# A change to a kernel

A Trainium2 kernel in Tile for eight cores. Each change is traced through the code before it is run; then its result is given, and at the end why.

## The inputs

From the reference program:

~~~python
D_MODEL = 1024
BATCH = 1
SEQ = 512
DEPTH = 2
CTX_LEN = 256
GRID_W = 64
N_POOL_GROUPS = 4
POOL_GROUP = 128
POOL_WIDTH = N_POOL_GROUPS * POOL_GROUP
POOL_WINDOWS = (2, 4, 8, 16)
GLA_HEADS = 4
GLA_DK = 64
GLA_DV = 128
GLA_KW = GLA_HEADS * GLA_DK
GLA_VW = GLA_HEADS * GLA_DV
GATE_RANK = 16
GATE_TAU = 16.0
CHUNK = 64
D_FF = 2816
N_MOD = 9
EPS = 1e-6
OFF_K = 0
OFF_V = OFF_K + GLA_KW
OFF_AF = OFF_V + GLA_VW
OFF_AB = OFF_AF + GATE_RANK
OFF_Q = OFF_AB + GATE_RANK
OFF_R = OFF_Q + GLA_KW
OFF_POOL = OFF_R + GLA_VW
OFF_GP = OFF_POOL + POOL_WIDTH
OFF_GG = OFF_GP + D_MODEL
IN_COLS = OFF_GG + D_MODEL
kernel_name = "hybrid_pool_gla_macaron_dit"
_drawn_inputs = setup_float32
def setup_float32(seed: int = 0) -> dict:
    key = jax.random.key(0)
    ks = jax.random.split(key, 24)
    f32 = jnp.float32
    L = DEPTH
    def nrm(k, shape, fan):
        return jax.random.normal(k, shape, f32) * (fan ** -0.5)
    def near_one(k, shape):
        return 1.0 + 0.02 * jax.random.normal(k, shape, f32)
    def small(k, shape, s):
        return s * jax.random.normal(k, shape, f32)
    return {
        "x": jax.random.normal(ks[0], (BATCH, SEQ, D_MODEL), f32),
        "c": jax.random.normal(ks[1], (BATCH, D_MODEL), f32),
        "ctx": jax.random.normal(ks[2], (BATCH, CTX_LEN, D_MODEL), f32),
        "c_ctx": jax.random.normal(ks[3], (D_MODEL,), f32),
        "w_mod": nrm(ks[4], (L, D_MODEL, N_MOD * D_MODEL), D_MODEL),
        "b_mod": small(ks[5], (L, N_MOD * D_MODEL), 0.02),
        "norm_w": near_one(ks[6], (L, 3, D_MODEL)),
        "ffn1_up": nrm(ks[7], (L, D_MODEL, 2 * D_FF), D_MODEL),
        "ffn1_down": nrm(ks[8], (L, D_FF, D_MODEL), D_FF),
        "w_in": nrm(ks[9], (L, D_MODEL, IN_COLS), D_MODEL),
        "w_af_up": nrm(ks[10], (L, GATE_RANK, GLA_KW), GATE_RANK),
        "b_af": small(ks[11], (L, GLA_KW), 0.1),
        "w_ab_up": nrm(ks[12], (L, GATE_RANK, GLA_KW), GATE_RANK),
        "b_ab": small(ks[13], (L, GLA_KW), 0.1),
        "gla_norm_w": near_one(ks[14], (L, GLA_DV)),
        "pool_w": nrm(ks[15], (L, N_POOL_GROUPS, POOL_GROUP, POOL_GROUP), POOL_GROUP),
        "pool_scale": near_one(ks[16], (L, POOL_WIDTH)),
        "w_br_pool": nrm(ks[17], (L, POOL_WIDTH, D_MODEL), POOL_WIDTH),
        "w_br_gla": nrm(ks[18], (L, GLA_VW, D_MODEL), GLA_VW),
        "w_out": nrm(ks[19], (L, D_MODEL, D_MODEL), D_MODEL),
        "ffn2_up": nrm(ks[20], (L, D_MODEL, 2 * D_FF), D_MODEL),
        "ffn2_down": nrm(ks[21], (L, D_FF, D_MODEL), D_FF),
        "final_norm_w": near_one(ks[22], (D_MODEL,)),
    }
def setup_float32(seed=0):
    import zlib
    import numpy as np
    out = dict(_drawn_inputs(seed))
    spreads = {}
    factors = {'b_af': 3.124, 'b_ab': 3.597, 'gla_norm_w': 8.0, 'pool_scale': 6.014, 'final_norm_w': 2.82}
    for name, (base, spread) in spreads.items():
        noise = np.random.default_rng([zlib.crc32(name.encode()), seed]).standard_normal(out[name].shape)
        drawn = base * np.exp(spread * noise) if base else spread * noise
        out[name] = __import__('jax').numpy.asarray(drawn.astype(out[name].dtype))
    for name, factor in factors.items():
        out[name] = (out[name] * factor).astype(out[name].dtype)
    return out
def setup_inputs():
    return {k: jnp.asarray(v).astype(jnp.bfloat16) for k, v in setup_float32(0).items()}
~~~

## The kernel

This version passes the check below. Parts that the changes do not touch are left out, as marked.

~~~python
import numpy as np
import ml_dtypes
from concourse import mybir
import concourse.bass as bass
G = [list(range(8))]
ACT = mybir.ActivationFunctionType
OP = mybir.AluOpType
BF = mybir.dt.bfloat16
F32 = mybir.dt.float32
I32 = mybir.dt.int32
U16 = mybir.dt.uint16
EPS = 1e-6
# ... lines 13 to 32 left out
        for half in range(2):
# ... lines 34 to 39 left out
def _const_mats():
    ident = np.eye(128, dtype=np.float32)
    ones = np.ones((128, 128), np.float32)
    sm = np.ones((128, 256), np.float32)
# ... lines 44 to 49 left out
def kernel(tc, ins, outs):
# ... lines 51 to 56 left out
    es = ExitStack()
    with es:
        cp = es.enter_context(tc.sbuf_pool(name="const", bufs=1))
        wp = es.enter_context(tc.sbuf_pool(name="wts", bufs=1))
        ap_ = es.enter_context(tc.sbuf_pool(name="act", bufs=2))
# ... lines 62 to 64 left out
        half = pid % 2
        lab = ["init"]
        def ps(shape, dt=F32, tag="mm", bufs=None):
            bufs = bufs or {"mm": 5, "sm": 3}[tag]
            return pb.tile(shape, dt, name=f"ph_{lab[0]}_", tag=tag, bufs=bufs)
        SYNC = mybir.DependencyInfo(mybir.DependencyClass.Sync, mybir.DependencyReason.DATA)
        NOSYNC = mybir.DependencyInfo(mybir.DependencyClass.NoSync, mybir.DependencyReason.DATA)
        def after(a, b, info=NOSYNC):
            tc.add_manual_dep(a.ins, b.ins.name, info, reason="order")
# ... lines 74 to 82 left out
        cm = cp.tile([128, 512], BF, name="cm")
        vraw = [cp.tile([128, 128], BF, name=f"vraw{l}") for l in range(2)]
        xin = cp.tile([96, 1024], BF, name="xin")
        wmod = [wp.tile([128, 9216], BF, name="wmod0", tag="wmod", bufs=1)]
# ... lines 87 to 99 left out
        craw = cp.tile([2, 128], BF, name="craw")
        sdma(out=cm[:], in_=cm_d[:, :])
        sdma(out=craw[0:1, :], in_=ins["c"][0:1, bass.ds(pid * 128, 128)])
        sdma(out=craw[1:2, :], in_=ins["c_ctx"][bass.ds(pid * 128, 128)].unsqueeze(0))
        dma(out=wmod[0][:, 0:2048], in_=ins["w_mod"][0, :, 0:2048])
        dma(out=xin[64:96, :], in_=ins["ctx"][0, bass.ds(pid * 32, 32), :])
        dma(out=xin[0:32, :], in_=ins["x"][0, bass.ds(pid * 32, 32), :])
        dma(out=xin[32:64, :], in_=ins["x"][0, bass.ds(pid * 32 + 256, 32), :])
        for l in range(2):
            nc.vector.memset(vraw[l][0:32, :], 0.0)
            nc.vector.memset(vraw[l][96:128, :], 0.0)
# ... lines 111 to 126 stand in the diff
            for o, n, s in ((0, 64, head * 64), (64, 32, None), (96, 64, 800 + head * 64), (160, 128, 1056 + head * 128),
                            (288, 128, 256 + head * 128), (416, 128, 1568 + head * 128),
                            (544, 128, 2080 + pid * 128), (672, 128, 3104 + pid * 128)):
                dma(out=wi[:, :, o:o + n], in_=src[:, :, 768:800] if s is None else src[:, :, bass.ds(s, n)])
            W[l]["wi"] = wi
            gw = wp.tile([128, 128], BF, name=f"gw{l}")
            nc.vector.memset(gw[64:96, :], 0.0)
            dma(out=gw[64:80, 0:64], in_=ins["w_af_up"][l, :, bass.ds(head * 64, 64)])
            dma(out=gw[80:96, 64:128], in_=ins["w_ab_up"][l, :, bass.ds(head * 64, 64)])
            W[l]["gw"] = gw
            pw = wp.tile([128, 128], BF, name=f"pw{l}")
            dma(out=pw[:], in_=ins["pool_w"][l, bass.ds(head, 1)].rearrange("o p q -> (o p) q"))
            W[l]["pw"] = pw
            wb = wp.tile([128, 2, 4, 128], BF, name=f"wb{l}")
            dma(out=wb[:, 0], in_=ins["w_br_gla"][l].rearrange("(h p) c -> p h c", p=128)[:, :, bass.ds(pid * 128, 128)])
            dma(out=wb[:, 1], in_=ins["w_br_pool"][l].rearrange("(h p) c -> p h c", p=128)[:, :, bass.ds(pid * 128, 128)])
            W[l]["wb"] = wb
# ... lines 144 to 152 stand in the diff
        dma(out=pm[:], in_=pm_d[bass.ds(pid, 1)].rearrange("o p c -> (o p) c"))
        amask = cp.tile([128, 256], U16, name="amask")
        dma(out=amask[:], in_=mk_d[:, :])
        load_ffn(0, 2)
        wmod.append(wp.tile([128, 9216], BF, name="wmod1", tag="wmod", bufs=1))
        for q in range(3):
            dma(out=wmod[1][:, q * 3072:(q + 1) * 3072], in_=ins["w_mod"][1, :, q * 3072:(q + 1) * 3072])
        load_ffn(1, 1)
# ... lines 161 to 168 left out
        def rsqrt(ms, n, nm):
            sh = ap_.tile([128, n], I32, name="rq_s" + nm)
            y = ap_.tile([128, n], F32, name="rq_y" + nm)
            t = ap_.tile([128, n], F32, name="rq_t" + nm)
            nc.vector.tensor_scalar(sh[:], ms.bitcast(I32), 1, None, OP.logical_shift_right)
            nc.vector.tensor_scalar(y[:].bitcast(I32), sh[:], -1.0, float(0x5F3759DF), OP.mult, OP.add)
            for _ in range(2):
                nc.vector.scalar_tensor_tensor(t[:], y[:], -0.5, y[:], OP.mult, OP.mult)
                nc.vector.tensor_tensor(t[:], t[:], ms, OP.mult)
                nc.vector.scalar_tensor_tensor(y[:], t[:], 1.5, y[:], OP.add, OP.mult)
# ... lines 179 to 209 stand in the diff
            nc.vector.tensor_tensor(t4[:, 0], t4[:, 0], t4[:, 1], OP.add)
            dst = modv[l][:].rearrange("p a f j -> p (a f) j")[:, f0:f1, :]
            nc.vector.tensor_tensor(dst, t4[:, 0].rearrange("p (f j) -> p f j", j=2),
                                    vec[l][:, 2 + f0:2 + f1].unsqueeze(2).to_broadcast([128, n, 2]), OP.add)
            for i in range(3):
                if f0 <= (3 * i + 1) * 8 < f1:
                    nc.vector.scalar_tensor_tensor(gsc[l][:, i], modv[l][:, 3 * i + 1], 1.0,
                                                   vec[l][:, 74 + 8 * i:82 + 8 * i].unsqueeze(2).to_broadcast([128, 8, 2]), OP.add, OP.mult)
# ... lines 218 to 266 stand in the diff
                for e in range(2):
                    fm = 2 * q + e
                    for k in range(nk):
                        nc.tensor.matmul(pt[:, e], lhsT=lhs(k, fm), rhs=rhs(k), start=k == 0, stop=k == nk - 1)
                    o = snd[:, :, fm, :]
                    i = pt[:, e].rearrange("p (r t) -> p r t", t=32)
                    g = modv[l][:, gi, fm, KIND[s]:KIND[s] + 1]
                    if e:
                        nc.vector.tensor_scalar(o, i, g, None, OP.mult)
# ... lines 276 to 289 stand in the diff
                pt = ps([128, 2, 256])
                for ab in range(2):
                    for fm in range(8):
                        nc.tensor.matmul(pt[0:M, ab], lhsT=up[:, fm, ab, m * 128:m * 128 + M], rhs=hT[:, fm, :], start=fm == 0, stop=fm == 7)
                sa = ap_.tile([128, 256], F32, name="sa")
# ... lines 295 to 308 stand in the diff
        class Mix:
            def __init__(self, nm, streams, l, h, full):
                self.nm, self.streams, self.l, self.h, self.full = nm, streams, l, h, full
                self.ns = ns = len(streams)
                self.nch = nch = 2 * ns
                self.own = 128 * ns
                def t(sh, dt, n):
                    return ap_.tile(sh, dt, name=n + nm, bufs=1)
                self.bcum = t([128, nch * 128], F32, "bcum")
                self.bm = t([128, 2, nch], F32, "bm")
                self.sl = t([128, 3, nch], F32, "sl")
                self.kt = t([128, nch * 128], BF, "kt")
# ... lines 321 to 327 stand in the diff
            wi, gw = W[l]["wi"], W[l]["gw"]
            h = hv[s]
            c0 = 2 * si
            L = f"{s}{l}prj"
            lab[0] = L
# ... lines 333 to 374 stand in the diff
            nc.vector.tensor_copy(sl[0:64, 0, fs], bm[0:64, 0, fs])
            nc.vector.tensor_copy(sl[64:128, 0, bsl], bm[64:128, 0, fs])
            nc.vector.tensor_scalar(sl[0:64, 1, fs], ch[0:64, :, 127], 1.0 / 16, None, OP.mult)
# ... lines 378 to 388 stand in the diff
                nc.tensor.transpose(pt[:], m.kt[:, c * 128:(c + 1) * 128], ident)
                nc.scalar.activation(m.ktT[:, c, :], pt[:], ACT.Copy)
            yield 0.15
            yield ("lat", 0.4)
            for c in range(c0, c0 + 2):
                lab[0] = L
                pkv = ps([128, 128], tag="sm")
                nc.tensor.matmul(pkv[:], lhsT=m.ktT[:, c, :], rhs=m.vu[:, c, 0:128], start=True, stop=True)
                rc = nch - 1 - c
# ... lines 398 to 400 left out
        def mix_states(m, s0):
            nch = m.nch
            m.st = [s0]
            for s in range(nch):
# ... lines 405 to 408 left out
                nc.vector.scalar_tensor_tensor(n[:], m.st[s][:], m.sl[:, 1, s:s + 1], m.kvs[:, s, :], OP.mult, OP.add)
                m.st.append(n)
        def mix_own(m):
            nm, l, ns, nch, own, h = m.nm, m.l, m.ns, m.nch, m.own, m.h
            wi = W[l]["wi"]
            L = f"{nm}{l}own"
            lab[0] = L
            m.snd = ap_.tile([128, 2, own], BF, name="gs" + nm, bufs=1)
            pp_ = ps([128, own])
# ... lines 418 to 424 stand in the diff
            pr = ps([128, ns, 128])
# ... lines 426 to 433 stand in the diff
            nc.tensor.matmul(py[:], lhsT=W[l]["pw"][:], rhs=pbf[:], start=True, stop=True)
            nc.vector.tensor_scalar(m.snd[:, 1], py[:], vec[l][:, 99:100], None, OP.mult)
# ... lines 436 to 456 stand in the diff
                for i in range(ns):
# ... lines 458 to 470 stand in the diff
            yield ("lat", 1.5)
            lab[0] = L
            po = ps([128, ns, 128])
            for i in range(ns):
# ... lines 475 to 488 stand in the diff
            yield ("lat", 2.0)
            lab[0] = L
            pt = ps([128, ns, 128], BF, tag="sm")
            for i in range(ns):
                nc.tensor.transpose(pt[:, i], og[:, i], ident)
            nc.scalar.activation(m.snd[:, 0], pt[:].rearrange("p i t -> p (i t)"), ACT.Copy, scale=vec[l][:, 98:99])
            m.rcv = ap_.tile([128, 8, 2, own], BF, name="gr" + nm, bufs=1)
            exch(m.rcv[:].rearrange("p r a t -> p r (a t)"), m.snd[:].rearrange("p a t -> p (a t)"), AG, nm)
            yield 0.1
            yield ("lat", 4.0 if ns == 2 else 3.0)
        tgs = {}
        def mix_gates(m, s):
            l = m.l
            wi = W[l]["wi"]
            h = hv[s]
            lab[0] = f"{s}{l}gat"
            pg = ps([128, 2, 256])
            for e in range(2):
# ... lines 507 to 514 stand in the diff
            l = m.l
            wb, wo = W[l]["wb"], W[l]["wo"]
            tg = tgs[s]
            lab[0] = f"{s}{l}br"
            py = ps([128, 2, 256])
            for e in range(2):
                for h in range(4):
                    if m.ns == 2:
                        r_, o_ = m.rcv[:, 2 * h + m.streams.index(s), e, :], py[:, e]
                    else:
                        r_, o_ = m.rcv[:, 2 * h:2 * h + 2, e, :], py[:, e].rearrange("p (a t) -> p a t", a=2)
# ... lines 526 to 538 stand in the diff
        def signal(e, d=0.0):
# ... lines 540 to 550 stand in the diff
                m = mixes["X", l]
# ... lines 552 to 580 stand in the diff
                for j in range(2):
# ... lines 582 to 596 stand in the diff
                mix_states(m, zero_state)
                signal(f"ctx{l}", 0.5)
                if l == 1:
                    return
# ... lines 601 to 616 stand in the diff
                    ready[n] = max(ready[n], events[blocked.pop(n)])
# ... lines 618 to 624 stand in the diff
                del gens[n]
                continue
# ... lines 627 to 633 stand in the diff
~~~

## The check

Each version is built for the chip and then run in the instruction-level simulator with its race detector on. The run must end, and the outputs must be finite and agree with the reference within bounds. A version can fail by a data race, a semaphore race, a deadlock, NaN or inf, wrong values, a read of memory that it has not written, or a refusal by the build. The simulator fills memory that was never written with NaN and refuses most reads of bytes that still belong to an earlier tile. Tile gives a tile its slot at its first write; tiles of one tag take their slots in the order in which the code first writes them, while other ready work may be reordered; a deadlock over slots is found when the kernel is built. The race detector takes semaphore waits and drains, with what follows from them, as order. Queue order serves between TensorE's matmuls and transposes, except in the row-tile case below; on another engine it does not order a compute instruction's write after an earlier compute instruction's read, whatever the distance. It also counts as data races, when nothing orders them, two engines on one PSUM bank and 32-partition quadrant, reads included; two matmuls from different row tiles of one tiling mode into one bank and quadrant; and two Pool instructions in which different Q7 cores both read or both write the same 16 partitions, the cores being counted from each operand's start partition. A wait on an engine's compute instruction covers its earlier compute instructions. Most reads of SBUF or PSUM bytes last written under another tensor's name are refused, padding included.

## Change 1, to the kernel above

~~~diff
--- before.py
+++ after.py
@@ -111,16 +111,21 @@
         load_vec(0, sdma)
         load_vec(1, sdma)
         W = [dict() for _ in range(2)]
-        def load_ffn(l, i):
+        def load_up(l, i):
             up = wp.tile([128, 8, 2, FS], BF, name=f"up{i}_{l}", tag="big", bufs=3)
-            dn = wp.tile([128, 3, 1024], BF, name=f"dn{i}_{l}", tag="dn", bufs=2)
             src = ins[f"ffn{i}_up"][l].rearrange("(k p) c -> p k c", p=128)
             for ab in range(2):
                 dma(out=up[:, :, ab, :], in_=src[:, :, bass.ds(pid * FS + ab * DFF, FS)])
+            W[l][f"up{i}"] = up
+        def load_dn(l, i):
+            dn = wp.tile([128, 3, 1024], BF, name=f"dn{i}_{l}", tag="dn", bufs=2)
             sd = ins[f"ffn{i}_down"][l]
             dma(out=dn[:, 0:2, :], in_=sd[bass.ds(pid * FS, 256), :].rearrange("(k p) c -> p k c", p=128))
             dma(out=dn[0:96, 2, :], in_=sd[bass.ds(pid * FS + 256, 96), :])
-            W[l][f"up{i}"], W[l][f"dn{i}"] = up, dn
+            W[l][f"dn{i}"] = dn
+        def load_ffn(l, i):
+            load_up(l, i)
+            load_dn(l, i)
         def load_mix(l):
             wi = wp.tile([128, 8, 800], BF, name=f"wi{l}", tag="big", bufs=3)
             src = ins["w_in"][l].rearrange("(k p) c -> p k c", p=128)
@@ -144,9 +149,10 @@
             wo = wp.tile([128, 1024], BF, name=f"wo{l}")
             dma(out=wo[:], in_=ins["w_out"][l, bass.ds(pid * 128, 128), :])
             W[l]["wo"] = wo
-        load_ffn(0, 1)
+        load_up(0, 1)
         dma(out=wmod[0][:, 2048:4608], in_=ins["w_mod"][0, :, 2048:4608])
         dma(out=wmod[0][:, 4608:], in_=ins["w_mod"][0, :, 4608:])
+        load_dn(0, 1)
         depth[0] = 2
         load_mix(0)
         pm = cp.tile([128, 1280], BF, name="pm")
@@ -179,31 +185,29 @@
             return y
         def bc(ap2, n):
             return ap2.unsqueeze(2).to_broadcast([128, 8, n])
+        vec = [cp.tile([128, 128], F32, name=f"vec{l}") for l in range(2)]
         csil = cp.tile([128, 2], BF, name="csil")
-        ct = ps([128, 2], BF, tag="sm")
-        nc.tensor.transpose(ct[:], craw[:], cm[0:2, 0:2])
-        nc.scalar.activation(csil[:], ct[:], ACT.Silu)
-        vec = []
+        modv = [cp.tile([128, 9, 8, 2], F32, name=f"mod{l}") for l in range(2)]
+        gsc = [cp.tile([128, 3, 8, 2], F32, name=f"gsc{l}") for l in range(2)]
+        xs = {s: cp.tile([128, 8, 32], F32, name="x" + s) for s in "CAB"}
+        KIND = {"A": 0, "B": 0, "C": 1}
         def make_vec(l):
             vt = ps([128, 128], BF, tag="sm")
             n = 109
             nc.tensor.transpose(vt[:, 0:n], vraw[l][0:n, :], cm[0:n, 0:n])
-            v = cp.tile([128, 128], F32, name=f"vec{l}")
-            nc.vector.tensor_copy(v[:, 0:n], vt[:, 0:n])
-            vec.append(v)
-        make_vec(0)
-        modv = [cp.tile([128, 9, 8, 2], F32, name=f"mod{l}") for l in range(2)]
-        gsc = [cp.tile([128, 3, 8, 2], F32, name=f"gsc{l}") for l in range(2)]
+            nc.vector.tensor_copy(vec[l][:, 0:n], vt[:, 0:n])
         def mod_part(l, f0, f1):
             lab[0] = f"mod{l}{f0}"
             n = f1 - f0
             mp = ps([128, n, 2], tag="sm")
             for f in range(f0, f1):
                 nc.tensor.matmul(mp[:, f - f0, :], lhsT=wmod[l][:, f * 128:(f + 1) * 128], rhs=csil[:], start=True, stop=True)
-            snd = cp.tile([128, n * 2], F32, name=f"ms{l}_{f0}", tag="ms")
+            snd = cp.tile([128, n * 2], F32, name=f"ms{l}_{f0}")
             rcv = cp.tile([128, 8, n * 2], F32, name=f"mr{l}_{f0}", tag="mr")
             nc.vector.tensor_copy(snd[:], mp[:].rearrange("p f j -> p (f j)"))
             exch(rcv[:], snd[:], AG, "M")
+            yield n * 0.026
+            yield ("free", 2.5)
             t4 = cp.tile([128, 4, n * 2], F32, name=f"mt{l}_{f0}", tag="mt")
             nc.vector.tensor_tensor(t4[:], rcv[:, 0:4], rcv[:, 4:8], OP.add)
             nc.vector.tensor_tensor(t4[:, 0:2], t4[:, 0:2], t4[:, 2:4], OP.add)
@@ -218,49 +222,68 @@
                 g = 3 * i + 2
                 if f0 <= g * 8 < f1:
                     nc.vector.tensor_scalar(modv[l][:, g], modv[l][:, g], 0.5, None, OP.mult)
-        xs = {}
-        xps = ps([128, 8, 96], BF)
-        for fm in range(8):
-            nc.tensor.transpose(xps[:, fm, :], xin[:, fm * 128:(fm + 1) * 128], cm[0:96, 0:96])
-        for i, s in enumerate("ABC"):
-            xs[s] = cp.tile([128, 8, 32], F32, name="x" + s)
-            nc.vector.tensor_copy(xs[s][:], xps[:, :, 32 * i:32 * i + 32])
-        mod_part(0, 0, 16)
-        KIND = {"A": 0, "B": 0, "C": 1}
+        def stream_m():
+            ct = ps([128, 2], BF, tag="sm")
+            nc.tensor.transpose(ct[:], craw[:], cm[0:2, 0:2])
+            nc.scalar.activation(csil[:], ct[:], ACT.Silu)
+            g0 = mod_part(0, 0, 16)
+            yield next(g0)
+            xps = ps([128, 8, 96], BF)
+            for fm in range(8):
+                nc.tensor.transpose(xps[:, fm, :], xin[:, fm * 128:(fm + 1) * 128], cm[0:96, 0:96])
+            for s in "CAB":
+                i = "ABC".index(s)
+                nc.vector.tensor_copy(xs[s][:], xps[:, :, 32 * i:32 * i + 32])
+            make_vec(0)
+            signal("x")
+            yield 0.8
+            yield from g0
+            signal("mod00")
+            yield ("lat", 4.0)
+            yield from mod_part(0, 16, 72)
+            signal("mod0")
+            yield ("ev", "modgo")
+            make_vec(1)
+            yield from mod_part(1, 0, 72)
+            signal("mod1")
         hc = cp.tile([128, 8, 256], BF, name="hC")
         hx = cp.tile([128, 8, 512], BF, name="hX")
         hv = {"C": hc[:], "A": hx[:, :, 0:256], "B": hx[:, :, 256:512]}
-        def norm_send(s, l, i):
-            lab[0] = f"{s}{l}nrm{i}"
+        def norm_send(s, l, i, dl=None):
             x = xs[s]
             j = KIND[s]
-            sq = ap_.tile([128, 8, 32], BF, name="sq")
+            if dl is not None:
+                nc.vector.tensor_tensor(x[:], x[:], dl[:], OP.add)
+            sq = ap_.tile([128, 8, 32], BF, name="sq" + s, bufs=1)
             nc.scalar.activation(sq[:], x[:], ACT.Square)
-            xg = ap_.tile([128, 8, 32], F32, name="xg")
+            yield ("free", 0.4)
+            if l is not None and i == 0:
+                yield ("ev", "mod00" if l == 0 else "mod1")
+            xg = ap_.tile([128, 8, 32], F32, name="xg" + s, bufs=1)
             gv = gsc[l][:, i, :, j] if l is not None else vec[0][:, 101:109]
             nc.vector.tensor_tensor(xg[:], x[:], bc(gv, 32), OP.mult)
-            yield ("lat", 0.5)
+            yield ("lat", 0.4)
             lab[0] = f"{s}{l}nrm{i}"
             st = ps([128, 32], tag="sm")
             for fm in range(8):
                 nc.tensor.matmul(st[:], lhsT=ones, rhs=sq[:, fm, :], start=fm == 0, stop=fm == 7)
-            ms = ap_.tile([128, 32], F32, name="ms")
+            ms = ap_.tile([128, 32], F32, name="ms" + s, bufs=1)
             nc.vector.tensor_scalar(ms[:], st[:], 1.0 / 1024, EPS, OP.mult, OP.add)
-            r = rsqrt(ms[:], 32, "n")
+            r = rsqrt(ms[:], 32, "n" + s)
             rb = r[:].unsqueeze(1).to_broadcast([128, 8, 32])
-            h = ap_.tile([128, 8, 32], BF, name="hs")
+            h = ap_.tile([128, 8, 32], BF, name="hs" + s, bufs=1)
             if l is None:
                 nc.vector.tensor_tensor(h[:], xg[:], rb, OP.mult)
                 yield 0.2
-                yield ("lat", 1.8)
+                yield ("lat", 1.5)
                 return h
             nc.vector.tensor_tensor(xg[:], xg[:], rb, OP.mult)
             nc.vector.tensor_tensor(h[:], xg[:], bc(modv[l][:, 3 * i, :, j], 32), OP.add)
             exch(hv[s].rearrange("p f (r t) -> p f r t", t=32), h[:], AGH, s)
             yield 0.2
-            yield ("lat", 5.5)
+            yield ("lat", 4.7)
         def out_proj(s, l, gi, lhs, nk, rhs):
-            snd = ap_.tile([128, 8, 8, 32], BF, name="snd", bufs=3)
+            snd = ap_.tile([128, 8, 8, 32], BF, name="snd" + s, bufs=1)
             for q in range(4):
                 lab[0] = f"{s}{l}out{gi}"
                 pt = ps([128, 2, 256])
@@ -276,14 +299,14 @@
                     else:
                         nc.scalar.activation(o, i, ACT.Copy, scale=g)
                 yield 0.262 * nk
-            dl = ap_.tile([128, 8, 32], BF, name="dl", bufs=3)
+            dl = ap_.tile([128, 8, 32], BF, name="dl" + s, bufs=1)
             exch(dl[:].rearrange("p f t -> p (f t)"), snd[:].rearrange("p r f t -> p r (f t)"), RS, s)
-            nc.vector.tensor_tensor(xs[s][:], xs[s][:], dl[:], OP.add)
-            yield ("lat", 5.0)
+            yield ("free", 5.0)
+            return dl
         def ffn(s, l, i):
             up, dn = W[l][f"up{i}"], W[l][f"dn{i}"]
             hT = hv[s]
-            hf = ap_.tile([128, 3, 256], BF, name="hf")
+            hf = ap_.tile([128, 3, 256], BF, name="hf" + s, bufs=1)
             for m in range(3):
                 lab[0] = f"{s}{l}F{i}"
                 M = 128 if m < 2 else 96
@@ -295,14 +318,16 @@
                 nc.scalar.activation(sa[0:M], pt[0:M, 0], ACT.Silu)
                 nc.vector.tensor_tensor(hf[0:M, m], sa[0:M], pt[0:M, 1], OP.mult)
                 yield 2.1
-            yield ("lat", 0.8)
+            if l == 0 and i == 1:
+                yield ("ev", "mod0")
+            yield ("lat", 0.7)
             def lhs(k, fm):
                 K = 128 if k < 2 else 96
                 return dn[0:K, k, fm * 128:(fm + 1) * 128]
             def rhs(k):
                 K = 128 if k < 2 else 96
                 return hf[0:K, k]
-            yield from out_proj(s, l, 2 if i == 1 else 8, lhs, 3, rhs)
+            return (yield from out_proj(s, l, 2 if i == 1 else 8, lhs, 3, rhs))
         zero_state = cp.tile([128, 128], F32, name="zst")
         nc.vector.memset(zero_state[:], 0.0)
         ctx_state = [cp.tile([128, 128], F32, name=f"cst{l}") for l in range(2)]
@@ -321,7 +346,6 @@
                 self.vu = t([128, nch, 256], BF, "vu")
                 self.ktT = t([128, nch, 128], BF, "ktT")
                 self.kvs = t([128, nch, 128], F32, "kvs")
-                self.lastexp = None
         def mix_part(m, s):
             l, nch = m.l, m.nch
             si = m.streams.index(s)
@@ -333,42 +357,44 @@
             pk = ps([128, 256])
             for fm in range(8):
                 nc.tensor.matmul(pk[0:96], lhsT=wi[:, fm, 0:96], rhs=h[:, fm, :], start=fm == 0, stop=fm == 7)
-            aT = ap_.tile([128, 256], BF, name="aT")
-            nc.vector.tensor_copy(aT[64:96], pk[64:96])
+            ka = ap_.tile([128, 256], BF, name="ka" + s, bufs=1)
+            nc.vector.tensor_copy(ka[0:96], pk[0:96])
             yield 1.05
             lab[0] = L
-            pv = ps([128, 2, 256])
+            pv = ps([128, 256])
             for fm in range(8):
-                nc.tensor.matmul(pv[:, 0], lhsT=h[:, fm, 0:128], rhs=wi[:, fm, 288:544], start=fm == 0, stop=fm == 7)
+                nc.tensor.matmul(pv[:], lhsT=h[:, fm, 0:128], rhs=wi[:, fm, 288:544], start=fm == 0, stop=fm == 7)
+            nc.vector.tensor_copy(m.vu[:, c0, :], pv[:])
             yield 1.05
             lab[0] = L
             pz = ps([128, 256], tag="sm")
-            nc.tensor.matmul(pz[:], lhsT=gw[64:96, :], rhs=aT[64:96, :], start=True, stop=True)
-            u = ap_.tile([128, 256], F32, name="gu")
-            zm = ap_.tile([128, 256], F32, name="gz")
+            nc.tensor.matmul(pz[:], lhsT=gw[64:96, :], rhs=ka[64:96, :], start=True, stop=True)
+            u = ap_.tile([128, 256], F32, name="gu" + s, bufs=1)
+            zm = ap_.tile([128, 256], F32, name="gz" + s, bufs=1)
             bcol = vec[l][:, 100:101]
-            ab = nc.scalar.activation(u[:], pz[:], ACT.Abs, bias=bcol)
+            nc.scalar.activation(u[:], pz[:], ACT.Abs, bias=bcol)
             nc.vector.tensor_scalar(zm[:], pz[:], bcol, 0.0, OP.add, OP.min)
-            pre = nc.scalar.preload_act_table_set("natural_log_exp_and_others")
-            e1 = nc.scalar.activation(u[:], u[:], ACT.Exp, scale=-1.0)
-            after(pre, ab)
-            after(e1, pre)
+            nc.scalar.preload_act_table_set("natural_log_exp_and_others")
+            nc.scalar.activation(u[:], u[:], ACT.Exp, scale=-1.0)
             nc.scalar.activation(u[:], u[:], ACT.Ln, bias=1.0)
+            pv = ps([128, 256])
+            for fm in range(8):
+                nc.tensor.matmul(pv[:], lhsT=h[:, fm, 128:256], rhs=wi[:, fm, 288:544], start=fm == 0, stop=fm == 7)
+            yield 1.1
+            nc.vector.tensor_copy(m.vu[:, c0 + 1, :], pv[:])
+            yield ("free", 0.6)
+            bs = m.bcum[:, si * 256:(si + 1) * 256]
             nc.vector.tensor_tensor(zm[:], zm[:], u[:], OP.subtract)
-            bs = m.bcum[:, si * 256:(si + 1) * 256]
             nc.vector.tensor_tensor_scan(bs[0:64], smask[0:64], zm[0:64], 0.0, OP.mult, OP.add)
             nc.vector.tensor_tensor_scan(bs[64:128][:, ::-1], smask[64:128][:, ::-1], zm[64:128][:, ::-1], 0.0, OP.mult, OP.add)
-            for fm in range(8):
-                nc.tensor.matmul(pv[:, 1], lhsT=h[:, fm, 128:256], rhs=wi[:, fm, 288:544], start=fm == 0, stop=fm == 7)
-            nc.vector.tensor_copy(m.vu[:, c0:c0 + 2, :], pv[:])
-            yield 1.1
             ch = bs.rearrange("p (c t) -> p c t", t=128)
             bm, sl = m.bm, m.sl
             fs = slice(c0, c0 + 2)
             bsl = slice(nch - 1 - c0, nch - 3 - c0 if nch - 3 - c0 >= 0 else None, -1)
             nc.vector.tensor_scalar(bm[:, 0, fs], ch[:, :, 64], 1.0 / 16, None, OP.mult)
             nc.vector.tensor_scalar(bm[:, 1, fs], ch[:, :, 64], -1.0 / 16, None, OP.mult)
-            em = ap_.tile([128, 256], F32, name="em")
+            yield ("free", 1.6)
+            em = ap_.tile([128, 256], F32, name="em" + s, bufs=1)
             for c in range(2):
                 cs = slice(c * 128, (c + 1) * 128)
                 nc.scalar.activation(em[:, cs], bs[:, cs], ACT.Exp, scale=-1.0 / 16, bias=bm[:, 0, c0 + c:c0 + c + 1])
@@ -378,11 +404,12 @@
             nc.vector.tensor_scalar(sl[64:128, 1, bsl], ch[64:128, :, 0], 1.0 / 16, None, OP.mult)
             for hp, q in ((slice(0, 64), fs), (slice(64, 128), bsl)):
                 nc.vector.tensor_tensor(sl[hp, 2, q], sl[hp, 1, q], sl[hp, 0, q], OP.subtract)
-                m.lastexp = nc.scalar.activation(sl[hp, :, q], sl[hp, :, q], ACT.Exp)
+                nc.scalar.activation(sl[hp, :, q], sl[hp, :, q], ACT.Exp)
+            yield ("free", 0.7)
             cs = slice(si * 256, (si + 1) * 256)
-            nc.vector.tensor_tensor(m.kt[0:64, cs], pk[0:64], em[0:64], OP.mult)
-            nc.vector.tensor_tensor(m.kt[64:128, cs], pk[0:64], em[64:128], OP.mult)
-            yield ("lat", 6.0)
+            nc.vector.tensor_tensor(m.kt[0:64, cs], ka[0:64], em[0:64], OP.mult)
+            nc.vector.tensor_tensor(m.kt[64:128, cs], ka[0:64], em[64:128], OP.mult)
+            yield ("lat", 0.8)
             for c in range(c0, c0 + 2):
                 lab[0] = L
                 pt = ps([128, 128], BF, tag="sm")
@@ -418,7 +445,7 @@
             for c in range(nch):
                 rhs = pm[:, c * 256:(c + 1) * 256] if ns == 2 else pm[:, 1024 + c * 128:1152 + c * 128]
                 nc.tensor.matmul(pp_[:], lhsT=m.vu[:, c, 128:256], rhs=rhs, start=c == 0, stop=c == nch - 1)
-            pbf = ap_.tile([128, own], BF, name="pbf", bufs=1)
+            pbf = ap_.tile([128, own], BF, name="pbf" + m.nm, bufs=1)
             nc.vector.tensor_copy(pbf[:], pp_[:])
             yield 0.26 * ns
             lab[0] = L
@@ -426,8 +453,8 @@
             for i in range(ns):
                 for fm in range(8):
                     nc.tensor.matmul(pr[:, i], lhsT=h[:, fm, bass.ds(half * own + i * 128, 128)], rhs=wi[:, fm, 160:288], start=fm == 0, stop=fm == 7)
-            m.sr = ap_.tile([128, ns, 128], F32, name="sr", bufs=1)
-            after(nc.scalar.activation(m.sr[:], pr[:], ACT.Silu), m.lastexp)
+            m.sr = ap_.tile([128, ns, 128], F32, name="sr" + m.nm, bufs=1)
+            m.pr = pr
             yield 0.55 * ns
             lab[0] = L
             py = ps([128, own], tag="sm")
@@ -436,21 +463,22 @@
             pq = ps([64, own])
             for fm in range(8):
                 nc.tensor.matmul(pq[:], lhsT=wi[:, fm, 96:160], rhs=h[:, fm, bass.ds(half * own, own)], start=fm == 0, stop=fm == 7)
-            epo = ap_.tile([128, own], F32, name="epo", bufs=1)
+            epo = ap_.tile([128, own], F32, name="epo" + m.nm, bufs=1)
             for i in range(ns):
-                m.lastexp = nc.scalar.activation(epo[:, i * 128:(i + 1) * 128], m.bcum[:, bass.ds(half * own + i * 128, 128)], ACT.Exp,
+                nc.scalar.activation(epo[:, i * 128:(i + 1) * 128], m.bcum[:, bass.ds(half * own + i * 128, 128)], ACT.Exp,
                                      scale=1.0 / 16, bias=m.bm[:, 1, bass.ds(half * ns + i, 1)])
-            m.qt = ap_.tile([128, own], BF, name="qt", bufs=1)
+            m.qt = ap_.tile([128, own], BF, name="qt" + m.nm, bufs=1)
             nc.vector.scalar_tensor_tensor(m.qt[0:64], pq[:], 0.125, epo[0:64], OP.mult, OP.mult)
             nc.vector.scalar_tensor_tensor(m.qt[64:128], pq[:], 0.125, epo[64:128], OP.mult, OP.mult)
+            nc.scalar.activation(m.sr[:], m.pr[:], ACT.Silu)
             yield 0.6 * ns
         def mix_attn(m):
             nm, l, ns, nch, own = m.nm, m.l, m.ns, m.nch, m.own
             L = f"{nm}{l}att"
             lab[0] = L
-            kown = ap_.tile([128, own], BF, name="kown", bufs=1)
+            kown = ap_.tile([128, own], BF, name="kown" + m.nm, bufs=1)
             nc.vector.tensor_copy(kown[:], m.kt[:, bass.ds(half * own, own)])
-            vown = ap_.tile([128, ns, 128], BF, name="vown", bufs=1)
+            vown = ap_.tile([128, ns, 128], BF, name="vown" + m.nm, bufs=1)
             nc.vector.tensor_copy(vown[:], m.vu[:, bass.ds(half * ns, ns), 0:128])
             pa = [ps([128, own]), ps([128, own])]
             for d in range(2):
@@ -458,13 +486,13 @@
                     cs = slice(i * 128, (i + 1) * 128)
                     dp = slice(64 * d, 64 * d + 64)
                     nc.tensor.matmul(pa[d][:, cs], lhsT=kown[dp, cs], rhs=m.qt[dp, cs], start=True, stop=True)
-            at = ap_.tile([128, own], BF, name="at", bufs=1)
+            at = ap_.tile([128, own], BF, name="at" + m.nm, bufs=1)
             nc.vector.tensor_copy(at[:], pa[1][:])
             nc.vector.copy_predicated(at[:], amask[:, 0:own], pa[0][:])
-            ssc = ap_.tile([128, nch, 128], BF, name="ssc", bufs=1)
+            ssc = ap_.tile([128, nch, 128], BF, name="ssc" + m.nm, bufs=1)
             for s in range(nch):
                 nc.vector.tensor_scalar(ssc[:, s, :], m.st[s][:], m.sl[:, 0, s:s + 1], None, OP.mult)
-            sown = ap_.tile([128, ns, 128], BF, name="sown", bufs=1)
+            sown = ap_.tile([128, ns, 128], BF, name="sown" + m.nm, bufs=1)
             nc.vector.tensor_copy(sown[0:64], ssc[0:64, bass.ds(half * ns, ns)])
             nc.vector.tensor_copy(sown[64:128, ::-1], ssc[64:128, bass.ds(half * (-ns) + (nch - ns), ns)])
             yield 0.13 * ns
@@ -475,14 +503,14 @@
                 cs = slice(i * 128, (i + 1) * 128)
                 nc.tensor.matmul(po[:, i], lhsT=at[:, cs], rhs=vown[:, i], start=True, stop=False)
                 nc.tensor.matmul(po[:, i], lhsT=m.qt[:, cs], rhs=sown[:, i], start=False, stop=True)
-            junk = ap_.tile([128, ns, 128], BF, name="junk", bufs=1)
+            junk = ap_.tile([128, ns, 128], BF, name="junk" + m.nm, bufs=1)
             ss = ap_.tile([128, ns], F32, name="ss" + nm, bufs=1)
             for i in range(ns):
                 nc.scalar.activation(junk[:, i], po[:, i], ACT.Square, accum_out=ss[:, i:i + 1])
             ms = ap_.tile([128, ns], F32, name="oms" + nm, bufs=1)
             nc.vector.tensor_scalar(ms[:], ss[:], 1.0 / 128, EPS, OP.mult, OP.add)
             rr = rsqrt(ms[:], ns, "o" + nm)
-            og = ap_.tile([128, ns, 128], BF, name="og", bufs=1)
+            og = ap_.tile([128, ns, 128], BF, name="og" + m.nm, bufs=1)
             for i in range(ns):
                 nc.vector.scalar_tensor_tensor(og[:, i], po[:, i], rr[:, i:i + 1], m.sr[:, i], OP.mult, OP.mult)
             yield 0.2 * ns
@@ -507,8 +535,7 @@
                 for fm in range(8):
                     nc.tensor.matmul(pg[:, e], lhsT=wi[:, fm, 544 + 128 * e:672 + 128 * e], rhs=h[:, fm, :], start=fm == 0, stop=fm == 7)
             tg = ap_.tile([128, 2, 256], F32, name="tg" + s, bufs=1)
-            th = nc.scalar.activation(tg[:], pg[:], ACT.Tanh, scale=0.5)
-            after(th, m.lastexp)
+            nc.scalar.activation(tg[:], pg[:], ACT.Tanh, scale=0.5)
             tgs[s] = tg
             yield 2.1
         def mix_out(m, s):
@@ -526,13 +553,13 @@
                     nc.tensor.matmul(o_, lhsT=wb[:, e, h, :], rhs=r_, start=h == 0, stop=h == 3)
             m0 = ap_.tile([128, 256], F32, name="m0", bufs=1)
             m1 = ap_.tile([128, 256], F32, name="m1", bufs=1)
-            mg = ap_.tile([128, 256], BF, name="mg")
+            mg = ap_.tile([128, 256], BF, name="mg" + s, bufs=1)
             nc.vector.scalar_tensor_tensor(m1[:], tg[:, 1], 1.0, py[:, 0], OP.add, OP.mult)
             nc.vector.scalar_tensor_tensor(m0[:], tg[:, 0], 1.0, py[:, 1], OP.add, OP.mult)
             nc.vector.tensor_tensor(mg[:], m0[:], m1[:], OP.add)
             yield 1.05
             yield ("lat", 1.2)
-            yield from out_proj(s, l, 5, lambda k, fm: wo[:, fm * 128:(fm + 1) * 128], 1, lambda k: mg[:])
+            return (yield from out_proj(s, l, 5, lambda k, fm: wo[:, fm * 128:(fm + 1) * 128], 1, lambda k: mg[:]))
         now = [0.0]
         events = {}
         mixes = {}
@@ -540,11 +567,12 @@
             events[e] = now[0] + d
         stage = {}
         def stream_x(s):
+            yield ("ev", "x")
             yield from norm_send(s, 0, 0)
             for l in range(2):
                 stage[s] = 3 * l
-                yield from ffn(s, l, 1)
-                yield from norm_send(s, l, 1)
+                dl = yield from ffn(s, l, 1)
+                yield from norm_send(s, l, 1, dl)
                 stage[s] = 3 * l + 1
                 if ("X", l) not in mixes:
                     mixes["X", l] = Mix("X", "AB", l, hx, True)
@@ -552,29 +580,31 @@
                 yield from mix_part(m, s)
                 signal(f"prj{s}{l}")
                 if s == "A":
+                    yield ("ev", f"sr{l}")
                     yield from mix_gates(m, s)
                 else:
                     yield ("ev", f"prjA{l}")
                     yield from mix_own(m)
+                    signal(f"sr{l}")
                     yield ("ev", f"ctx{l}")
                     mix_states(m, ctx_state[l])
                     yield from mix_gates(m, s)
                     yield from mix_attn(m)
                     signal(f"attn{l}")
                 yield ("ev", f"attn{l}")
-                yield from mix_out(m, s)
-                yield from norm_send(s, l, 2)
+                dl = yield from mix_out(m, s)
+                yield from norm_send(s, l, 2, dl)
                 stage[s] = 3 * l + 2
-                yield from ffn(s, l, 2)
+                dl = yield from ffn(s, l, 2)
                 if l == 0:
-                    yield from norm_send(s, 1, 0)
-            y = yield from norm_send(s, None, None)
-            yt = ap_.tile([128, 2, 128], BF, name="yt")
+                    yield from norm_send(s, 1, 0, dl)
+            y = yield from norm_send(s, None, None, dl)
+            yt = ap_.tile([128, 2, 128], BF, name="yt" + s, bufs=1)
             for j in range(2):
                 pt = ps([128, 128], BF, tag="sm")
                 nc.tensor.transpose(pt[:], y[:, 4 * j:4 * j + 4, :].rearrange("p f t -> p (f t)"), ident)
                 nc.vector.tensor_copy(yt[:, j], pt[:])
-            fin = ap_.tile([128, 8, 2, 128], BF, name="fin")
+            fin = ap_.tile([128, 8, 2, 128], BF, name="fin" + s, tag="snd" + s, bufs=1)
             exch(fin[:].rearrange("p r j c -> p r (j c)"), yt[:].rearrange("p j c -> p (j c)"), AG, s)
             o4 = out[0, 256 * "AB".index(s):256 * "AB".index(s) + 256, :].rearrange("(r t) (j f c) -> f t r j c", t=32, j=2, f=4)
             for f in range(4):
@@ -582,15 +612,12 @@
                     eng = nc.sync if (f + j) % 2 else nc.scalar
                     eng.dma_start(out=o4[f, :, :, j], in_=fin[32 * f:32 * f + 32, :, j])
         def stream_c():
+            yield ("ev", "x")
             yield from norm_send("C", 0, 0)
-            mod_part(0, 16, 72)
             for l in range(2):
                 stage["C"] = 3 * l
-                yield from ffn("C", l, 1)
-                yield from norm_send("C", l, 1)
-                if l == 0:
-                    make_vec(1)
-                    mod_part(1, 0, 72)
+                dl = yield from ffn("C", l, 1)
+                yield from norm_send("C", l, 1, dl)
                 stage["C"] = 3 * l + 1
                 m = Mix("C", "C", l, hc, l == 0)
                 yield from mix_part(m, "C")
@@ -601,16 +628,20 @@
                 yield from mix_own(m)
                 yield from mix_gates(m, "C")
                 yield from mix_attn(m)
-                yield from mix_out(m, "C")
-                yield from norm_send("C", l, 2)
+                dl = yield from mix_out(m, "C")
+                signal("modgo")
+                yield from norm_send("C", l, 2, dl)
                 stage["C"] = 3 * l + 2
-                yield from ffn("C", l, 2)
-                yield from norm_send("C", 1, 0)
-        gens = {"C": stream_c(), "A": stream_x("A"), "B": stream_x("B")}
+                dl = yield from ffn("C", l, 2)
+                yield from norm_send("C", 1, 0, dl)
+        gens = {"M": stream_m(), "C": stream_c(), "A": stream_x("A"), "B": stream_x("B")}
         ready = {n: 0.0 for n in gens}
         blocked = {}
+        free = set()
         stage.update({n: 0 for n in gens})
-        order = {"C": 0, "A": 1, "B": 2}
+        order = {"M": -1, "C": 0, "A": 1, "B": 2}
+        ENG = mybir.EngineType
+        es.enter_context(tc.manual_schedule(engines={ENG.PE, ENG.Activation, ENG.DVE, ENG.Pool}))
         while gens:
             for n in list(blocked):
                 if blocked[n] in events:
@@ -618,7 +649,8 @@
             live = [n for n in gens if n not in blocked]
             t = min(ready[n] for n in live)
             now[0] = max(now[0], t)
-            n = min((n for n in live if ready[n] <= now[0] + 1e-9), key=lambda n: (stage[n], order[n]))
+            n = min((n for n in live if ready[n] <= now[0] + 1e-9), key=lambda n: (n not in free, stage[n], order[n]))
+            free.discard(n)
             try:
                 item = next(gens[n])
             except StopIteration:
@@ -627,7 +659,9 @@
             if isinstance(item, float):
                 now[0] += item
                 ready[n] = now[0]
-            elif item[0] == "lat":
+            elif item[0] in ("lat", "free"):
                 ready[n] = now[0] + item[1]
+                if item[0] == "free":
+                    free.add(n)
             else:
                 blocked[n] = item[1]
~~~

### Trace

1. Hunks, in order.
- Loads: `load_ffn` is split into `load_up` (tag "big", 3 slots) and `load_dn` (tag "dn", 2 slots). `dn1_0` now loads after the rest of `wmod0`.
- Set-up: `vec`, `modv`, `gsc` and `xs` are allocated early. The transposes and `mod_part` become generators inside `stream_m`. `snd` in `mod_part` loses tag "ms".
- `norm_send`: takes `dl` and adds it to `x`; its tiles become per stream with `bufs=1`.
- `out_proj`, `ffn`: `dl` is returned; `snd`, `hf` and `dl` become per stream; `ffn` waits on event "mod0".
- `mix_part`: the PSUM tile `pk` is copied to the SBUF tile `ka`, rows 0:96. `pv` becomes two tiles. `kt` is formed from `ka`.
- `mix_own`: tile names become per mix; the Silu of `pr` moves to the end, through `m.pr`.
- `mix_attn`, `mix_gates`, `mix_out`: renames; the `after` order edges go.
- Streams: events "x", "mod00", "mod0", "mod1", "modgo" and `sr{l}`; `fin` shares tag `"snd" + s`.
- Driver: stream "M", the set `free`, and `manual_schedule` over PE, Activation, DVE and Pool.

2. Loads. Tag "big" is first written in the order `up1_0`, `wi0`, `up2_0`, `up1_1`; the fourth waits for the release of `up1_0`. Tag "dn" goes `dn1_0`, `dn2_0`, `dn1_1`; the third waits for the first. Does moving `dn1_0` after `wmod0` change either order? No: the order within each tag is unchanged, and `wmod0` waits for no compute. The issuing engine inside `dma` is on left-out lines.

3. `stream_m`: who writes each early-allocated tile before it is read? `csil` is written by the Silu, then `mod_part(0, 0, 16)` reads it. `yield next(g0)` stops `g0` after its `exch`. `make_vec(0)` then writes `vec[0][:, 0:109]`, and only afterwards does `yield from g0` reach the add that reads `vec[l][:, 2 + f0:2 + f1]`, columns 2:18. `xs` is written for C, A and B before `signal("x")`, on which the three streams wait. For layer 1, `make_vec(1)` precedes `mod_part(1, 0, 72)`. These close.

4. Modulation readers. `norm_send` with l=0, i=0 needs f 0..15, and waits on "mod00" before the first `gsc` read. `ffn` with l=0, i=1 reads gate `modv[0][:, 2]`, f 16..23, in `out_proj`, after "mod0". Later layer-0 norms follow that `ffn`. Layer 1 waits on "mod1" in its i=0 norm. All reads follow their writers in the trace.

5. Events: can every stream be blocked at once? M waits on "modgo", which C signals after its layer-0 `mix_out`. C needs only "x", "mod00" and "mod0" up to there, all from M before that wait. C's layer-1 norm waits on "mod1", which M then gives. A waits on `sr{l}`, signalled by B after `mix_own`; B waits on `prjA{l}`, which A signals before its own wait. B then waits on `ctx{l}` from C, and A on `attn{l}` from B. There is no cycle.

6. PSUM slots under a fixed order. Does any tile live across yields so that a later allocation waits for an instruction still later in the trace? "mm" has 5 slots. The second `pv` lives over `yield 1.1`, and `pr` lives to the Silu at the end of `mix_own`; each stream holds at most one of them at a yield. Two other streams can therefore hold two, and the peak local need is `pa`, two tiles, giving 4 of 5. `pq` beside `pr` is also two in one stream. The slots come from a free pool, so a held tile costs one slot and does not block a rotation. This closes.

7. SBUF slots with `bufs=1`. `hf`, `hs`, `xg`, `snd` and `dl` of stream s are reused only by the next call of the same stream. For `dl`: `exch` writes it, the following `norm_send` reads it, and the next `out_proj` comes later. `fin` and `snd` both take 2048 bf16 elements, 4096 bytes, and `fin` comes after the last `snd` was sent. For "mr" and "mt", M runs its three parts one after another. `m0` and `m1` are not live at a yield. `pbf`, `qt` and the like are split between X and C, so one mix no longer waits for the other. The growth is about 13 KiB a partition, of which the `fin` sharing offsets 8 KiB.

8. Residual. `out_proj` formerly added `dl` to `xs[s]`. Now every return is passed on: `ffn` to `norm_send(s, l, 1, dl)`, `mix_out` to norm 2, `ffn` 2 to the layer-1 norm or the final norm. C at l=1 returns before it needs more. No add is lost.

9. Removed `after` edges. They ordered only ScalarE activation-table work. `u` goes Abs, Exp, Ln through one tile, so true dependencies hold it. `m.sr` is written by the moved Silu before `mix_attn` reads it, and `m.pr` was filled by `pr`'s matmuls. This closes.

10. `ka`. `nc.vector.tensor_copy(ka[0:96], pk[0:96])` writes rows 0:96. The gate matmul reads rows 64:96 and the `kt` products read rows 0:64, so every byte read is written. Are the operands legal for DVE?
- First product: `m.kt[0:64, cs], ka[0:64], em[0:64]`. Both inputs are SBUF and start at partition 0.
- Second product: `m.kt[64:128, cs], ka[0:64], em[64:128]`. Both inputs are SBUF; one starts at partition 0, quadrant 0, and the other at partition 64, quadrant 2.
Before the change the first operand was `pk[0:64]`, in PSUM, so the instruction had only one SBUF input. The Trainium skill (VectorE: DVE Perf Modes) states that the compiler back end compares the start partitions of the SBUF inputs of `tensor_tensor` and refuses the instruction with NCC_IBIR297 when they differ.

11. Could Tile make this legal? It makes later DVE instructions wait behind such an instruction, which answers the hang but not the operand check: the instruction still has inputs at 0 and 64. It is emitted in every `mix_part` call, for C, A and B in both layers, so it does not depend on a schedule.

12. Do other changed lines share the pattern? `scalar_tensor_tensor(m.qt[64:128], pq[:], 0.125, epo[64:128], ...)` keeps `pq` in PSUM, so it has one SBUF input. The scans take `smask[64:128]` with `zm[64:128]`, and `sl[hp, ...]` uses one half for both inputs. `x` plus `dl` both start at 0. Only the second `kt` product differs.

13. Weighing. The event graph, slots, residual path and first writes close. One certain fault remains: the second `kt` product has SBUF inputs starting at partitions 0 and 64. It is met at build, before any simulation. The doubt is whether this build applies that check, since Tile has a rule for running such an instruction; if it does not, the values are right and the version would pass. The forecast is a refusal by the build.

Verdict before the run: the build refuses it (chance of passing: 35 in 100).

### Result

The version passed the check.

## Why change 1 passed

A near version deadlocked:

~~~text
concourse.bass_interp.DeadlockException: Deadlock detected!
Tile ph_mod016__386 (needed by I-387, InstMatmult from kernel.py::204) is waiting for a slot of tag 'sm' of pool 'psb' (bufs=3); all of that tag's slots are held by ph_A0nrm0__326, ph_B0nrm0__356, ph_C0nrm0__296.
Tile xg_294 (needed by I-295, InstTensorTensor from kernel.py::264) is waiting for a slot of tag 'xg' (without tag= or offset=, a tile's tag is its name) of pool 'act' (bufs=2); all of that tag's slots are held by xg_290, xg_292.
Tile wmod1_181 (needed by I-182, InstDMACopy from kernel.py::77) is waiting for a slot of tag 'wmod' of pool 'wts' (bufs=1); all of that tag's slots are held by wmod0_117.
[cut]
~~~

From that version to this one (the hunks that bear on the fault; 18 others are left out):

~~~diff
--- before.py
+++ after.py
@@ -255,10 +255,10 @@
             if dl is not None:
                 nc.vector.tensor_tensor(x[:], x[:], dl[:], OP.add)
-            sq = ap_.tile([128, 8, 32], BF, name="sq")
+            sq = ap_.tile([128, 8, 32], BF, name="sq" + s, bufs=1)
             nc.scalar.activation(sq[:], x[:], ACT.Square)
             yield ("free", 0.4)
             if l is not None and i == 0:
                 yield ("ev", "mod00" if l == 0 else "mod1")
-            xg = ap_.tile([128, 8, 32], F32, name="xg")
+            xg = ap_.tile([128, 8, 32], F32, name="xg" + s, bufs=1)
             gv = gsc[l][:, i, :, j] if l is not None else vec[0][:, 101:109]
             nc.vector.tensor_tensor(xg[:], x[:], bc(gv, 32), OP.mult)
~~~

The place most likely to break is `xg` in `norm_send`. It is written before `yield ("lat", 0.4)` and last read after it. All three streams wait on "mod00". After the signal the driver traces the `xg` writes of C, A and B at one virtual time, before any stream's tail.

`manual_schedule` names the DVE among its engines. The near version's message fits that engine keeping traced order. There `xg` had tag 'xg' with bufs=2. I-295 waits for a slot held by `xg_290` and `xg_292`, which by the driver's order (C, A, B) are those of C and A. Their last readers are DVE instructions traced behind I-295, so neither side can move.

The other lines follow. The `st` tiles `ph_C0nrm0__296`, `ph_A0nrm0__326` and `ph_B0nrm0__356` fill 'sm', because their DVE reads also stand behind I-295. `ph_mod016__386` then finds no slot, and `wmod1_181` waits for `wmod0_117`, which those matmuls read.

`name="xg" + s, bufs=1` gives each stream its own slot. A stream's next `xg` write comes only after its own tail, so no write waits on a later DVE read. The rule comes from the message and the code: under a fixed order, a tile's slot must not depend on a release traced later on the same engine. Tile found the deadlock while building, so nothing reached a chip.

The trace in hindsight. Step 13 went wrong, building on steps 10 and 11, whose account of the operands and of the page is true. It took `m.kt[64:128, cs], ka[0:64], em[64:128]`, with SBUF inputs starting at 0 and 64, as a certain refusal. The assumption was that this check runs the back end's NCC_IBIR297 comparison. The Trainium skill's VectorE page does state that refusal for `tensor_tensor`, but the passing version contains this line and was accepted, so this check did not apply that refusal. Tile's own rule, which makes later DVE instructions wait behind such an operand pair, was weighed in step 11 as an answer to the hang alone. No run on a chip is given. Step 13 also called the fault certain and doubted it in the same step.

Step 7 listed `xg` among the tiles reused only by their own stream, which is the right reason. It did not note that `xg` stays live over `("lat", 0.4)` while three streams reach the same point, nor that the DVE order makes a shared tag with two slots fatal. Step 6 asked that question for PSUM only.

To carry over. When generators traced in a fixed engine order share a tag, count the streams that hold a tile of it over a yield. With more holders than slots, check whether the releasing reads come later on the engine that must make the next first write.
